# A change to a kernel

A Trainium2 kernel in raw Bass. Each change is traced through the code before it is run; then its result is given, and at the end why.

## The inputs

From the reference program:

~~~python
D_MODEL = 1024
BATCH = 1
SEQ = 256
DEPTH = 1
GRID_W = 64
EPS = 1e-6
GLA_HEADS = 4
GLA_DK = 64
GLA_DV = 128
GLA_RANK = 16
GLA_NORMALIZER = 16.0
GLA_CHUNK = 64
ATT_HEADS = 8
ATT_KV_HEADS = 2
ATT_DH = 64
Q_BLOCK = 128
ROPE_THETA = 10000.0
N_EXPERTS = 32
TOP_K = 4
D_FF = D_MODEL
SWIGLU_ALPHA = 1.702
SWIGLU_LIMIT = 7.0
EXPERT_BLOCK = 256
GLA_QK = GLA_HEADS * GLA_DK
GLA_V = GLA_HEADS * GLA_DV
ATT_Q = ATT_HEADS * ATT_DH
ATT_KV = ATT_KV_HEADS * ATT_DH
D_MIX = GLA_V + ATT_Q
IN_SPLITS = (GLA_QK, GLA_QK, GLA_V, GLA_V, GLA_RANK, GLA_RANK, ATT_Q, ATT_KV, ATT_KV)
D_IN = GLA_QK * 2 + GLA_V * 2 + GLA_RANK * 2 + ATT_Q + ATT_KV * 2
kernel_name = "hybrid_gla_axialgqa_moe_encoder"
_drawn_inputs = setup_inputs
def setup_inputs(seed: int = 0) -> dict:
    key = jax.random.key(seed)
    ks = jax.random.split(key, 20)
    f32 = jnp.float32
    L = DEPTH
    def nrm(k, shape, scale):
        return jax.random.normal(k, shape, f32) * scale
    def gain(k, shape):
        return 1.0 + 0.05 * jax.random.normal(k, shape, f32)
    return {
        "x": nrm(ks[0], (BATCH, SEQ, D_MODEL), 1.0),
        "mix_norm_g": gain(ks[1], (L, D_MODEL)),
        "w_in": nrm(ks[2], (L, D_MODEL, D_IN), D_MODEL ** -0.5),
        "w_gate_f": nrm(ks[3], (L, GLA_RANK, GLA_QK), GLA_RANK ** -0.5),
        "b_gate_f": nrm(ks[4], (L, GLA_QK), 0.1),
        "w_gate_b": nrm(ks[5], (L, GLA_RANK, GLA_QK), GLA_RANK ** -0.5),
        "b_gate_b": nrm(ks[6], (L, GLA_QK), 0.1),
        "gla_head_g": gain(ks[7], (L, GLA_DV)),
        "q_norm_g": gain(ks[8], (L, ATT_DH)),
        "k_norm_g": gain(ks[9], (L, ATT_DH)),
        "w_out": nrm(ks[10], (L, D_MIX, D_MODEL), D_MIX ** -0.5),
        "ffn_norm_g": gain(ks[11], (L, D_MODEL)),
        "w_router": nrm(ks[12], (L, D_MODEL, N_EXPERTS), D_MODEL ** -0.5),
        "b_router": nrm(ks[13], (L, N_EXPERTS), 0.01),
        "w1": nrm(ks[14], (L, N_EXPERTS, D_MODEL, 2 * D_FF), D_MODEL ** -0.5),
        "b1": nrm(ks[15], (L, N_EXPERTS, 2 * D_FF), 0.02),
        "w2": nrm(ks[16], (L, N_EXPERTS, D_FF, D_MODEL), D_FF ** -0.5),
        "b2": nrm(ks[17], (L, N_EXPERTS, D_MODEL), 0.02),
        "final_norm_g": gain(ks[18], (D_MODEL,)),
    }
def setup_inputs(seed=0):
    import zlib
    import numpy as np
    out = dict(_drawn_inputs(seed))
    spreads = {}
    factors = {'q_norm_g': 4.03, 'k_norm_g': 3.393, 'b1': 5.42, 'b2': 6.244}
    for name, (base, spread) in spreads.items():
        noise = np.random.default_rng([zlib.crc32(name.encode()), seed]).standard_normal(out[name].shape)
        drawn = base * np.exp(spread * noise) if base else spread * noise
        out[name] = __import__('jax').numpy.asarray(drawn.astype(out[name].dtype))
    for name, factor in factors.items():
        out[name] = (out[name] * factor).astype(out[name].dtype)
    return out
~~~

## The kernel

This version passes the check below. Parts that the changes do not touch are left out, as marked.

~~~python
from contextlib import ExitStack
import numpy as np
import concourse.bass as bass
from concourse import mybir
F32 = mybir.dt.float32
I32 = mybir.dt.int32
U32 = mybir.dt.uint32
BF16 = mybir.dt.bfloat16
ALU = mybir.AluOpType
ACT = mybir.ActivationFunctionType
AX = mybir.AxisListType
P = 128
SEQ = 256
TILES = SEQ // P
D = 1024
KD = D // P
EPS = 1e-6
GRID_W = 64
GLA_HEADS, DK, DV, RANK, CHUNK = 4, 64, 128, 16, 64
GLA_NORMALIZER = 16.0
CHUNKS = SEQ // CHUNK
HEADS, KV_HEADS, DH = 8, 2, 64
ROPE_THETA = 10000.0
# ... lines 24 to 29 stand in the diff
C_GV = C_GK + GLA_QK
C_GR = C_GV + GLA_V
C_ZG = C_GR + GLA_V
C_AQ = C_ZG + 2 * RANK
C_AK = C_AQ + ATT_Q
C_AV = C_AK + ATT_KV
C_FIRST = C_GV
C_TAIL = C_AQ + 6 * DH
D_IN = C_AV + ATT_KV
CAP = 64
GROUPS = P // CAP
ROUNDS = SEQ // CAP
FG = FF // GROUPS
SUB = FG // P
SLOTS = 8
SLOT = 4096
B_ROWS = PARTS * EXPERTS
CONSTS = 3 + 4
LATE = 2
SENTINEL = 3e38
WORK = 14080
EARLY = (19, 31, 49)
OUTSIDE = len(EARLY)
TURN = 1
PAIRS_FROM = 72
SOON = (0, 1, 4)
FINE = (3, 4, 5)
W1_ROWS = SLOT // (2 * FF)
W2_ROWS = SLOT // D
W1_CHUNKS = KD // W1_ROWS
W2_CHUNKS = FF // (W2_ROWS * P)
PER_EXPERT = W1_CHUNKS + W2_CHUNKS
UNROLL = 4
PER_BODY = UNROLL * PER_EXPERT
# ... lines 64 to 81 left out
    before = as_bf16_pairs(p[:, None] < p[None, :])
# ... lines 83 to 96 left out
def encoder_layer(nc, x, w_in, w_out, w_router, w1, b1, w2, b2, gate_w, columns, rows, final_g,
                  c_keep, c_front, later, split, out):
    ctx = ExitStack()
    with ctx:
        def sb(name, shape, dt=F32):
            return ctx.enter_context(nc.sbuf_tensor(name, shape, dt))[tuple(slice(None) for _ in shape)]
# ... lines 103 to 105 left out
        h = sb("h", [P, TILES, D])
        tok = sb("tok", [P, TILES, D])
# ... lines 108 to 112 left out
        biases = sb("biases", [P, D])
# ... lines 114 to 121 left out
        stat = sb("stat", [P, 144])
# ... lines 123 to 185 left out
        fin_g = ring[:, 0:D]
        w_out_att = ring[:, 6 * SLOT:7 * SLOT].rearrange("p (k n) -> p k n", n=D)
        w_out_gla = ring[:, 7 * SLOT:8 * SLOT].rearrange("p (k n) -> p k n", n=D)
        early = [work[:, KD * SEQ + i * SLOT:KD * SEQ + (i + 1) * SLOT] for i in range(OUTSIDE - 1)]
        at_split = KD * SEQ + (OUTSIDE - 1) * SLOT
        early_rows = [tok.rearrange("p t d -> p (t d)"), work[:, at_split:at_split + SLOT // W1_ROWS]]
# ... lines 192 to 196 left out
        onehot = back(TILES, CAP)
        gatedT = back(TILES, P)
        xg = back(KD * CAP)
        res = back(D // GROUPS)
        assert back.at <= KD * SEQ
        back = Carve(work, at_split + SLOT // W1_ROWS)
        at_glu = back.at
        glu = back(FG)
        lin = back(FG)
        rows_sb = glu
        part_sb = back(TILES, P)
        gateT = part_sb.rearrange("p t c -> p (t c)")
        hidT = back(SUB, P)
        left = Carve(work, at_split)(TILES, D)
        assert back.at <= WORK
        b1_wide = tok.rearrange("p t d -> p (t d)")
        hT = [turned[:, :, 0:P], Carve(work, at_glu)(KD, P)]
        ffn_pairs = sb("ffn_pairs", [P, KD])
        bank = [ctx.enter_context(nc.psum_tensor(f"bank{i}", [P, 512], F32))[:, :] for i in range(8)]
        names = """xa0_in xa1_in xb_in win0_rest_in ident_done col_in const_in late_in w_out_att_in w_out_gla_in fin_g_in b1_in b2_in pairs_in stored
            sq_done var_done rstd_done xT_ps xT_v xT_a diag_done rms_ps rms_sb pass1 pass2 pass3
            zg_tok zgT_ps zg_sb gqk_sb raw_sb raw_sq hvar_done hrstd_done rope_done wr_done
            gates_ps gates_sb gabs gln arg_done exp_done gla_ready kk_done
            gv_sb gr_sb gr_sig swish_done sg_done qkT_ps qkT_sb
            score_ps nmax_done prob_done prob_normed probT_ps probT_a probT_v attT_ps attT_sb att_used
# ... lines 222 to 230 stand in the diff
        slot_in = [sem(f"slot_in{s}") for s in range(SLOTS)]
        pair_in = [sem(f"pair_in{s}") for s in range(SLOTS // PAIR)]
        piece_in = [sem(f"piece_in{i}") for i in range(GROUPS * len(FINE))]
        early_in = [sem(f"early_in{s}") for s in range(OUTSIDE)]
        Y = (0, 1, 3, 4)
        ATT_A, ATT_B = (1, 4), (0, 3)
        RAW_PARTS = 4
        PAIR_BANKS = ((0, 1), (3, 4))
        MIX = (2, 5)
        VALUES, BACKWARD = 6, 7
        PARTS_BANK = (6, 0)
        block = ctx.enter_context(nc.Block())
        ring_chunks = [c for c in range(WRITTEN * PER_BODY) if c not in EARLY]
        def slot_of(c):
            return (c - OUTSIDE + TURN) % SLOTS
        def ring_slot(c):
            return (ring_chunks.index(c) + TURN) % SLOTS
        def earlier_halves(i):
            return sum(1 for o in SOON if o + SLOTS <= i and (o + TURN) % SLOTS == (i + TURN) % SLOTS)
        def slot(s):
            return ring[:, s * SLOT:(s + 1) * SLOT]
        def halves(tile, i):
            n = W2_ROWS // GROUPS
            return tile.rearrange("p (m r) -> p m r", r=W2_ROWS)[:, :, i * n:(i + 1) * n]
        def row_of(chunk, r, width):
            return chunk[r] if isinstance(chunk, list) else chunk[:, r * width:(r + 1) * width]
        @block.sync
        def _(sp):
            for t in range(TILES):
                sp.dma_start(h[:, t, 0:D // 2], x[t * P:(t + 1) * P, 0:D // 2]).then_inc((S.xa0_in, S.xa1_in)[t], 16)
            sp.dma_start(w_in_sb[:, 0, 0:C_FIRST], w_in[0:P, 0:C_FIRST]).then_inc(win_in[0], 16)
            sp.dma_start(w_in_sb[:, 0, C_FIRST:], w_in[0:P, C_FIRST:]).then_inc(S.win0_rest_in, 16)
            for k in range(1, KD):
                sp.dma_start(w_in_sb[:, k, :], w_in[k * P:(k + 1) * P, :]).then_inc(win_in[k], 16)
                if k == 1:
                    for t in range(TILES):
                        sp.dma_start(h[:, t, D // 2:], x[t * P:(t + 1) * P, D // 2:]).then_inc(S.xb_in, 16)
# ... lines 268 to 300 left out
            def first_ring(s):
                c = (s - TURN) % SLOTS
                load(slot(s), slot_in[s], c // PER_EXPERT, c % PER_EXPERT)
            def load_early(i):
                load(early[i], early_in[i], EARLY[i] // PER_EXPERT, EARLY[i] % PER_EXPERT)
            def load_split(i):
                e, r = divmod(EARLY[i], PER_EXPERT)
# ... lines 308 to 330 left out
            for i in range(SLOTS, len(ring_chunks)):
                c, s = ring_chunks[i], ring_slot(ring_chunks[i])
                if i - SLOTS in SOON:
                    e, r = divmod(c, PER_EXPERT)
# ... lines 335 to 338 left out
                    sp.wait_ge(S.chunk_used, ring_chunks[i - SLOTS] + 1)
                    sp.dma_start(slot(s)[:, n:SLOT], rows_of(e, r)[:, at + n:at + SLOT]).then_inc(slot_in[s], 16)
                elif c < PAIRS_FROM:
                    sp.wait_ge(S.chunk_used, ring_chunks[i - SLOTS] + 1)
                    load(slot(s), slot_in[s], c // PER_EXPERT, c % PER_EXPERT)
                elif c % PAIR == 0:
                    sp.wait_ge(S.chunk_used, ring_chunks[i - SLOTS] + PAIR)
                    load_pair(s, c // PER_EXPERT, c % PER_EXPERT)
            sp.wait_ge(S.extra_done, 1)
            rounds = sp.value_load(extra[0:1, 0:1], min_val=0, max_val=ROUNDS - 1)
            bodies = EXPERTS // UNROLL
            last = rounds * bodies + (bodies - 1)
            with sp.Fori(WRITTEN, last) as it:
                for u in range(0, PER_BODY, PAIR):
                    q, r = divmod(u, PER_EXPERT)
                    s = slot_of(u)
                    sp.wait_ge(S.chunk_used, it * PER_BODY + (u - SLOTS + PAIR))
                    load_pair(s, (it * UNROLL + q) % EXPERTS, r)
            for u in range(PER_BODY):
                q, r = divmod(u, PER_EXPERT)
                sp.wait_ge(S.chunk_used, last * PER_BODY + (u - SLOTS + 1))
# ... lines 360 to 363 left out
            final_first = (EXPERTS - 1) * PER_EXPERT
            assert slot_of(final_first) == 0
            sp.wait_ge(S.chunk_used, last * PER_BODY + (final_first % PER_BODY + 1))
            sp.dma_start(fin_g, final_g.broadcast_to([P, D])).then_inc(S.fin_g_in, 16)
            for t in range(TILES):
                if t == 0:
                    sp.wait_ge(S.fin_a, 1)
                    sp.dma_start(out[0:P, 0:512], tok[:, 0, 0:512]).then_inc(S.stored, 16)
                sp.wait_ge(S.fin_v, t + 1)
                sp.dma_start(out[t * P:(t + 1) * P, 512:D], tok[:, t, 512:D]).then_inc(S.stored, 16)
            sp.wait_ge(S.stored, 16 * 2 * TILES)
        @block.gpsimd
        def _(pool):
# ... lines 377 to 404 left out
            for t in range(TILES):
                pool.wait_ge(S.var3, t + 1)
                rsqrt(stat[:, 4 + t:5 + t], stat[:, 2 + t:3 + t], 1).then_inc(S.rstd2, 1)
        @block.scalar
        def _(act):
            act.dma_start(col, columns).then_inc(S.col_in, 16)
            act.wait_ge(S.marks, 1)
            nc.scalar.activation(stat[:, 12:13], ones[:, 0:1], ACT.Copy)
            act.wait_ge(S.col_in, 16)
            for k in (2, 3, 6, 7):
                if k == 6:
                    act.wait_ge(S.xb_in, 16 * TILES)
                    nc.scalar.activation(rot.rearrange("p a b -> p (a b)")[:, 0:D], h[:, 0, :], ACT.Square,
                                         accum_out=stat[:, 0:1]).then_inc(S.sq_done, 1)
                act.wait_ge(S.xT_ps, k // 2 + 1)
                nc.scalar.activation(turned[:, k, :], bank[7][:, (k % 2) * SEQ:(k % 2 + 1) * SEQ], ACT.Copy,
                                     scale=mix_g[:, k:k + 1]).then_inc(S.xT_a, 1)
            act.wait_ge(S.rms_ps, 1)
            nc.scalar.activation(rms, bank[6][:, 0:SEQ], ACT.Copy).then_inc(S.rms_sb, 1)
            act.wait_ge(S.rstd_done, TILES)
            def raw_out(t):
# ... lines 426 to 430 left out
                nc.scalar.activation(by_head[:, 0, :, :], a[:, 2 * RANK:2 * RANK + 4 * DH].rearrange("p (b d) -> p b d", d=DH),
                                     ACT.Copy, scale=inv).then_inc(S.raw_sb, 1)
                nc.scalar.activation(by_head[:, 1, 0:2, :], a[:, 2 * RANK + 4 * DH:2 * RANK + 6 * DH].rearrange("p (b d) -> p b d", d=DH),
                                     ACT.Copy, scale=inv).then_inc(S.raw_sb, 1)
                act.wait_ge(S.pass1, TILES + t + 1)
                nc.scalar.activation(by_head[:, 1, 2:4, :], b[:, 0:2 * DH].rearrange("p (b d) -> p b d", d=DH),
                                     ACT.Copy, scale=inv).then_inc(S.raw_sb, 1)
                nc.scalar.activation(raw[:, t, ATT_Q:QK], b[:, 2 * DH:2 * DH + ATT_KV], ACT.Copy, scale=inv).then_inc(S.raw_sb, 1)
            raw_out(0)
            raw_out(1)
            for t in range(TILES):
                nc.scalar.activation(av[:, t, :], bank[ATT_B[t]][:, 2 * DH + ATT_KV:2 * DH + 2 * ATT_KV], ACT.Copy,
                                     scale=stat[:, 4 + t:5 + t]).then_inc(S.raw_sb, 1)
            act.wait_ge(S.raw_sb, RAW_PARTS * TILES)
            nc.scalar.activation(sq, raw, ACT.Square).then_inc(S.raw_sq, 1)
# ... lines 446 to 448 left out
            nc.scalar.activation(gA, gA, ACT.Exp, scale=-1.0).then_inc(S.gabs, 1)
# ... lines 450 to 452 left out
            nc.scalar.activation(gX, gA, ACT.Exp, scale=1.0 / GLA_NORMALIZER).then_inc(S.exp_done, 1)
            act.wait_ge(S.exp_done, 1)
            nc.scalar.activation(gA, gA, ACT.Exp, scale=-1.0 / GLA_NORMALIZER).then_inc(S.exp_done, 1)
            act.wait_ge(S.pass2, KD)
            act.wait_ge(S.hvar_done, 1)
            for t in range(TILES):
                nc.scalar.activation(gv[:, t, :], bank[6 + t][:, :], ACT.Copy, scale=stat[:, 4 + t:5 + t]).then_inc(S.gv_sb, 1)
            def gate_out():
                act.wait_ge(S.pass3, KD)
                for t in range(TILES):
                    nc.scalar.activation(sg[:, t, :], bank[MIX[t]][:, :], ACT.Copy, scale=stat[:, 4 + t:5 + t]).then_inc(S.gr_sb, 1)
            def attended(j):
                act.wait_ge(S.attT_ps, 2 * j + 2)
                nc.scalar.activation(turned[:, 4 + 2 * j:6 + 2 * j, :], bank[VALUES][:, :].rearrange("p (b t) -> p b t", t=SEQ),
                                     ACT.Copy).then_inc(S.attT_sb, 1)
            def weights_out(i):
# ... lines 469 to 471 left out
                nc.scalar.activation(probT[:, 0, :], bank[PAIR_BANKS[i % 2][0]][:, :], ACT.Copy).then_inc(S.probT_a, 1)
            def gla_scores(pair):
                act.wait_ge(S.mix_ps, pair + 1)
                nc.scalar.activation(mix[2 * pair], bank[MIX[0]][:, :], ACT.Copy).then_inc(S.mix_a, 1)
            for i in range(ATT_PAIRS):
# ... lines 477 to 489 left out
                if i == 0:
                    act.wait_ge(S.arg_done, 2)
                    nc.scalar.activation(gB, gB, ACT.Exp, scale=1.0 / GLA_NORMALIZER).then_inc(S.exp_done, 1)
                    nc.scalar.activation(gM, gM, ACT.Exp, scale=1.0 / GLA_NORMALIZER).then_inc(S.exp_done, 1)
# ... lines 494 to 501 left out
            for t in range(TILES):
                nc.scalar.activation(tok[:, t, GLA_V:D], sg[:, t, :], ACT.Sigmoid).then_inc(S.gr_sig, 1)
            act.wait_ge(S.ogla_ps, 2)
            for t in range(TILES):
                nc.scalar.activation(tok[:, t, 0:GLA_V], bank[MIX[t]][:, :], ACT.Square).then_inc(S.ogla_sq, 1)
            act.wait_ge(S.glaT_ps, 2)
            nc.scalar.activation(turned[:, 0:4, P:SEQ], bank[7][:, :].rearrange("p (k t) -> p k t", t=P),
                                 ACT.Copy).then_inc(S.glaT_a, 1)
            def square(t, nb):
                act.wait_ge(S.h_done, 2 * t + nb + 1)
                if t > 0:
                    act.wait_ge(S.hsq, nb + 1)
                cols = slice(nb * 512, (nb + 1) * 512)
                nc.scalar.activation(bank[MIX[nb]][:, :], h[:, t, cols], ACT.Square,
                                     accum_out=stat[:, 8 + 2 * t + nb:9 + 2 * t + nb]).then_inc(S.hsq, 1)
            def turned_out(t, half, b):
                act.wait_ge(S.hT_ps, 2 * t + half + 1)
                nc.scalar.activation(hT[t][:, half * 4:half * 4 + 4, :],
                                     bank[b][:, :].rearrange("p (k t) -> p k t", t=P), ACT.Copy).then_inc(S.hT_a, 1)
            def router_parts(t):
                act.wait_ge(S.parts_ps, t + 1)
                nc.scalar.activation(part_sb[:, t, :], bank[PARTS_BANK[t]][:, 0:P], ACT.Copy).then_inc(S.part_sb_done, 1)
# ... lines 524 to 535 left out
            act.wait_ge(S.gathered, 1)
            nc.scalar.activation(rows_sb[:, SEQ:2 * SEQ], bank[6][:, 0:SEQ], ACT.Copy).then_inc(S.rows_done, 1)
            def rows_out(n):
                act.wait_ge(S.gathered, n + 1)
                act.wait_ge(S.hid_ready, n)
                nc.scalar.activation(rows_sb, bank[6][:, :], ACT.Copy).then_inc(S.rows_done, 1)
            def expert(n):
                act.wait_ge(S.glu_ready, n + 1)
                nc.scalar.activation(bank[2][:, :], glu, ACT.Sigmoid, scale=ALPHA).then_inc(S.sig_ready, 1)
                rows_out(n + 1)
                act.wait_ge(S.hidT_ps, n + 1)
                nc.scalar.activation(hidT, bank[5][:, :].rearrange("p (s q) -> p s q", q=P), ACT.Copy)\
                    .then_inc(S.hidT_sb, 1)
                act.wait_ge(S.gatedT_ps, n + 1)
                nc.scalar.activation(gatedT, bank[7][:, 0:SEQ].rearrange("p (t q) -> p t q", q=P), ACT.Copy)\
                    .then_inc(S.gatedT_sb, 1)
                act.wait_ge(S.chunk_used, (n + 1) * PER_EXPERT)
                nc.scalar.activation(res, bank[6][:, :], ACT.Copy).then_inc(S.res_ready, 1)
            for n in range(UNROLL):
                expert(n)
            bodies = EXPERTS // UNROLL
            act.wait_ge(S.extra_done, 1)
            rounds = act.value_load(extra[0:1, 0:1], min_val=0, max_val=ROUNDS - 1)
            with act.Fori(1, rounds * bodies + (bodies - 1)) as it:
                for q in range(UNROLL):
                    expert(it * UNROLL + q)
            final = rounds * EXPERTS + (EXPERTS - 1)
            for q in range(UNROLL - 1):
                expert(rounds * EXPERTS + (EXPERTS - UNROLL + q))
            for i in range(GROUPS):
                act.wait_ge(S.glu_ready, final + (i + 1))
                nc.scalar.activation(halves(bank[2][:, :], i), halves(glu, i), ACT.Sigmoid, scale=ALPHA).then_inc(S.sig_ready, 1)
                act.wait_ge(S.hidT_ps, final + (i + 1))
                nc.scalar.activation(hidT[:, 2 * i:2 * i + 2, :], bank[(6, 2)[i]][:, 0:SEQ].rearrange("p (r q) -> p r q", q=P), ACT.Copy)\
                    .then_inc(S.hidT_sb, 1)
            act.wait_ge(S.gatedT_ps, final + 1)
# ... lines 572 to 588 stand in the diff
                nc.scalar.activation(tok[:, t, 0:512], tok[:, t, 0:512], ACT.Copy, scale=stat[:, 4 + t:5 + t]).then_inc(S.fin_a, 1)
            act.wait_ge(S.fin_a, TILES)
            act.dma_start(out[P:SEQ, 0:512], tok[:, 1, 0:512]).then_inc(S.stored, 16)
        @block.vector
        def _(dve):
            steps = [0]
            def step(ins):
                steps[0] += 1
                ins.then_inc(S.dve_step, 1)
                dve.wait_ge(S.dve_step, steps[0])
            def mean_eps(out_, in_, n):
                return nc.vector.tensor_scalar(out_, in_, 1.0 / n, EPS, ALU.mult, ALU.add)
            dve.wait_ge(S.col_in, 16)
            def x_out(k):
                dve.wait_ge(S.xT_ps, k // 2 + 1)
                nc.vector.tensor_scalar(turned[:, k, :], bank[6][:, (k % 2) * SEQ:(k % 2 + 1) * SEQ], mix_g[:, k:k + 1], None,
                                        ALU.mult).then_inc(S.xT_v, 1)
            x_out(0)
            x_out(1)
            dve.wait_ge(S.xb_in, 16 * TILES)
            step(nc.vector.scalar_tensor_tensor(swp.rearrange("p a b -> p (a b)")[:, 0:D], h[:, 1, :], 1.0, h[:, 1, :],
                                                ALU.mult, ALU.mult, accum_out=stat[:, 1:2]))
            x_out(4)
            x_out(5)
            dve.wait_ge(S.sq_done, 1)
            for t in range(TILES):
                mean_eps(stat[:, 2 + t:3 + t], stat[:, t:t + 1], D).then_inc(S.var_done, 1)
# ... lines 616 to 620 left out
            def part_of(i, n=1):
                rows_ = slice(i * EXPERTS, (i + n) * EXPERTS)
                return nc.vector.tensor_copy(b1_parts[rows_, :], b1_wide[rows_, :])
            def rest_of(i):
                rows_ = slice(i * EXPERTS, (i + 1) * EXPERTS)
# ... lines 626 to 635 left out
            for i, g in enumerate((q_g, k_g)):
                scale = DH ** -0.5 if i == 0 else 1.0
                for t in range(TILES):
                    nc.vector.scalar_tensor_tensor(tab[:, i, 0, t * DH:(t + 1) * DH], cos[:, t, :], scale, g,
                                                   ALU.mult, ALU.mult)
                    gs = g.rearrange("p (a f d) -> p a f d", a=2, f=2)
                    for f in range(2):
                        last = nc.vector.scalar_tensor_tensor(
                            tab[:, i, 1, t * DH:(t + 1) * DH].rearrange("p (a f d) -> p a f d", a=2, f=2)[:, :, f, :],
                            sin[:, t, :].rearrange("p (a f d) -> p a f d", a=2, f=2)[:, :, f, :], scale,
# ... lines 646 to 672 left out
            for i, scale in enumerate((DK ** -0.5, 1.0)):
                nc.vector.scalar_tensor_tensor(gqk[:, i, :].rearrange("p (g t) -> p g t", g=2),
                                               bank[MIX[i]][:, :].rearrange("p (g t) -> p g t", g=2), scale, rms2,
                                               ALU.mult, ALU.mult).then_inc(S.gqk_sb, 1)
            dve.wait_ge(S.raw_sq, 1)
            step(nc.vector.tensor_reduce(stat[:, 28:48], sq.rearrange("p t (h d) -> p (t h) d", d=DH), AX.X, ALU.add))
            mean_eps(stat[:, 8:28], stat[:, 28:48], DH).then_inc(S.hvar_done, 1)
# ... lines 680 to 685 left out
            for g in range(4):
                nc.vector.tensor_scalar(gM[:, g, :], bank[Y[g]][:, 0:SEQ], gate_b[:, g:g + 1], None, ALU.add).then_inc(S.gates_sb, 1)
            dve.wait_ge(S.dve_step, steps[0])
            step(nc.vector.tensor_tensor(rot, rot, swp, ALU.add))
# ... lines 690 to 697 left out
            nc.vector.tensor_tensor_scan(flat[1][:, 0:half], keep, flat[0][:, 0:half], 0.0, ALU.mult, ALU.add)
# ... lines 699 to 703 left out
            step(nc.vector.tensor_tensor_scan(flat[1][:, 2 * half - 1:half - 1:-1], keep, flat[0][:, 2 * half - 1:half - 1:-1],
                                              0.0, ALU.mult, ALU.add))
# ... lines 706 to 775 left out
            def gla_scores(pair):
# ... lines 777 to 779 left out
                for head in range(2):
                    blocks = mix[2 * pair + head].rearrange("p (s c i) -> p s c i", s=TILES, i=CHUNK)
                    for odd in range(2):
                        rows_ = slice(odd * CHUNK, (odd + 1) * CHUNK)
# ... lines 784 to 808 left out
            for t in range(TILES):
                dve.wait_ge(S.gr_sig, t + 1)
                nc.vector.tensor_tensor(sg[:, t, :], sg[:, t, :], tok[:, t, GLA_V:D], ALU.mult).then_inc(S.swish_done, 1)
            dve.wait_ge(S.ogla_sq, TILES)
            g8 = tok[:, :, 0:GLA_V].rearrange("p t (h d) -> p t h d", d=DV)
            for t in range(TILES):
                last = nc.vector.tensor_reduce(stat[:, 56 + 4 * t:60 + 4 * t], g8[:, t, :, :], AX.X, ALU.add)
            step(last)
            mean_eps(stat[:, 48:56], stat[:, 56:64], DV).then_inc(S.ogla_var, 1)
# ... lines 818 to 824 left out
            for t in range(TILES):
                nc.vector.tensor_tensor(tok[:, t, 0:GLA_V], tok[:, t, 0:GLA_V], sg[:, t, :], ALU.mult)\
# ... lines 827 to 829 left out
            def bias_select(n):
                nc.vector.tensor_scalar(sel, slots[0:B_ROWS, 0:CAP], 0.0, pick[0:B_ROWS, bass.ds(n, 1)], ALU.mult, ALU.add)\
                    .then_inc(S.sel_ready, 1)
            def add_h(t, nb):
                dve.wait_ge(S.h_ps, 2 * t + nb + 1)
                cols = slice(nb * 512, (nb + 1) * 512)
                nc.vector.tensor_tensor(h[:, t, cols], bank[Y[2 * t + nb]][:, :], h[:, t, cols], ALU.add).then_inc(S.h_done, 1)
# ... lines 837 to 840 left out
            def mean_square(t):
                dve.wait_ge(S.hsq, 2 * t + 2)
                step(mean_eps(stat[:, t:t + 1], stat[:, 8 + 2 * t:9 + 2 * t], D))
                nc.vector.scalar_tensor_tensor(stat[:, 2 + t:3 + t], stat[:, 9 + 2 * t:10 + 2 * t], 1.0 / D, stat[:, t:t + 1],
                                               ALU.mult, ALU.add).then_inc(S.var2, 1)
            def choose(t):
                dve.wait_ge(S.logit_ps, t + 1)
                dve.wait_ge(S.rstd2, t + 1)
                step(nc.vector.scalar_tensor_tensor(logit[:, t, 0:EXPERTS], bank[PARTS_BANK[t]][:, SEQ:SEQ + EXPERTS],
                                                    stat[:, 4 + t:5 + t], router_b, ALU.mult, ALU.add))
# ... lines 851 to 868 left out
            def first_mask(t):
                dve.wait_ge(S.rank_ps, t + 1)
                step(nc.vector.scalar_tensor_tensor(rank_t[:, t, 0:EXPERTS], bank[(1, 7)[t]][:, 0:EXPERTS], 1.0, chosen[:, t, :],
                                                    ALU.add, ALU.mult))
                nc.vector.tensor_scalar(onehot[:, t, :], slots[:, 0:CAP], rank_t[:, t, 0:1], stat[:, 4 + t:5 + t],
                                        ALU.is_equal, ALU.mult)\
                    .then_inc((S.onehot_first, S.onehot_ready)[t], 1)
            def tables():
                dve.wait_ge(S.wexp_done, TILES)
                step(nc.vector.tensor_tensor(weight, weight, chosen, ALU.mult))
                step(nc.vector.tensor_reduce(stat[:, 8:10], weight, AX.X, ALU.add))
# ... lines 880 to 887 left out
            def later_rounds():
                nc.vector.memset(rank_t[:, :, ROUNDS * EXPERTS:], 0.0)
                for r in range(1, ROUNDS):
                    last = nc.vector.tensor_scalar(rank_t[:, :, r * EXPERTS:(r + 1) * EXPERTS], rank_t[:, :, 0:EXPERTS], -1.0 * CAP * r,
                                                   None, ALU.add)
# ... lines 893 to 898 left out
                step(nc.vector.tensor_reduce(stat[0:1, 16:17], stat[0:1, 13:12 + ROUNDS], AX.X, ALU.add))
                nc.vector.tensor_copy(extra[0:1, 0:1], stat[0:1, 16:17]).then_inc(S.extra_done, 1)
            def gather_mask(n):
# ... lines 902 to 904 left out
                last.then_inc(S.onehot_ready, 1)
            def gathered_out(n):
                dve.wait_ge(S.turned_ps, n + 1)
                nc.vector.tensor_tensor(xg.rearrange("p (h r c) -> p h r c", h=GROUPS, c=CAP),
                                        bank[2][:, :].rearrange("p (r h c) -> p h r c", h=GROUPS, c=CAP),
                                        ffn_pairs.rearrange("p (h r o) -> p h r o", h=GROUPS, o=1).broadcast_to([P, GROUPS, W1_RUN, CAP]),
                                        ALU.mult).then_inc(S.xg_ready, 1)
            def half_rows_out():
                dve.wait_ge(S.half_gathered, 1)
                nc.vector.tensor_copy(rows_sb[:, 0:SEQ], bank[3][:, 0:SEQ]).then_inc(S.half_rows, 1)
            def half_out(half, b):
                n = KD // 2
                runs = W1_RUN // GROUPS
                dve.wait_ge((S.half_turned, S.turned_ps)[half], 1)
                nc.vector.tensor_tensor(xg[:, half * n * CAP:(half + 1) * n * CAP].rearrange("p (j r c) -> p j r c", j=GROUPS, c=CAP),
                                        bank[b][:, SEQ:2 * SEQ].rearrange("p (r j c) -> p j r c", j=GROUPS, c=CAP),
                                        ffn_pairs[:, half * n:(half + 1) * n].rearrange("p (j r o) -> p j r o", j=GROUPS, o=1)
                                        .broadcast_to([P, GROUPS, runs, CAP]), ALU.mult).then_inc((S.half_xg, S.xg_ready)[half], 1)
            def expert(n):
# ... lines 924 to 928 left out
                dve.wait_ge(S.gathered, n + 1)
                gather_mask(n + 1)
                dve.wait_ge(S.chunk_used, n * PER_EXPERT + W1_CHUNKS)
                nc.vector.tensor_scalar(glu, bank[2][:, :], LIMIT, None, ALU.min).then_inc(S.glu_ready, 1)
                nc.vector.tensor_scalar(lin, bank[5][:, :], LIMIT, -LIMIT, ALU.min, ALU.max).then_inc(S.dve_step, 1)
                dve.wait_ge(S.dve_step, n * 2 + (base + 1))
                nc.vector.scalar_tensor_tensor(lin, lin, 1.0, glu, ALU.add, ALU.mult).then_inc(S.dve_step, 1)
                dve.wait_ge(S.dve_step, n * 2 + (base + 2))
                dve.wait_ge(S.sig_ready, n + 1)
                nc.vector.tensor_tensor(lin, lin, bank[2][:, :], ALU.mult).then_inc(S.hid_ready, 1)
# ... lines 939 to 947 left out
            dve.wait_ge(S.gateT_ps, 1)
            nc.vector.tensor_copy(gateT[B_ROWS:P, :], bank[7][B_ROWS:P, 0:SEQ]).then_inc(S.gateT_sb, 1)
            base = steps[0]
            for n in range(UNROLL):
                expert(n)
            bodies = EXPERTS // UNROLL
            dve.wait_ge(S.extra_done, 1)
            rounds = dve.value_load(extra[0:1, 0:1], min_val=0, max_val=ROUNDS - 1)
            with dve.Fori(1, rounds * bodies + (bodies - 1)) as it:
                for q in range(UNROLL):
                    expert(it * UNROLL + q)
            final = rounds * EXPERTS + (EXPERTS - 1)
            for q in range(UNROLL - 1):
                expert(rounds * EXPERTS + (EXPERTS - UNROLL + q))
            dve.wait_ge(S.gatedT_ps, final)
            for t in range(TILES):
                last = nc.vector.tensor_scalar(gated[:, t, :], slots, rank_t[:, t, bass.ds(final, 1)],
                                               gate_t[:, t, bass.ds(final, 1)], ALU.is_equal, ALU.mult)
            last.then_inc(S.gated_ready, 1)
            dve.wait_ge(S.chunk_used, final * PER_EXPERT + W1_CHUNKS)
            for i in range(GROUPS):
                lin_i = halves(lin, i)
                nc.vector.tensor_scalar(halves(glu, i), halves(bank[2][:, :], i), LIMIT, None, ALU.min).then_inc(S.glu_ready, 1)
                nc.vector.tensor_scalar(lin_i, halves(bank[5][:, :], i), LIMIT, -LIMIT, ALU.min, ALU.max).then_inc(S.dve_step, 1)
                dve.wait_ge(S.dve_step, final * 2 + (base + 2 * i + 1))
                nc.vector.scalar_tensor_tensor(lin_i, lin_i, 1.0, halves(glu, i), ALU.add, ALU.mult).then_inc(S.dve_step, 1)
# ... lines 974 to 1000 stand in the diff
        @block.tensor
        def _(pe):
            mm = nc.tensor.matmul
            def warm(n):
                for _ in range(n):
                    mm(bank[0][:, 0:P], ones, ones, start=True, stop=True)
            pe.wait_ge(S.marks, 1)
            warm(7)
            pe.wait_ge(S.ident_done, 1)
            def turn_x(pair, t):
                for k in (2 * pair, 2 * pair + 1):
                    o = (k % 2) * SEQ + t * P
                    last = nc.tensor.transpose(bank[6 + pair % 2][:, o:o + P], h[:, t, k * P:(k + 1) * P], ident)
                if t == TILES - 1:
                    last.then_inc(S.xT_ps, 1)
            for t in range(TILES):
                pe.wait_ge((S.xa0_in, S.xa1_in)[t], 16)
                for pair in range(2):
                    turn_x(pair, t)
            warm(1)
            def turn_rest():
                pe.wait_ge(S.xb_in, 16 * TILES)
                for pair in range(2, KD // 2):
                    pe.wait_ge(S.xT_v if pair == 2 else S.xT_a, 2)
                    for t in range(TILES):
# ... lines 1026 to 1066 left out
            def gates():
# ... lines 1068 to 1070 left out
                for g in range(4):
                    low = slice(g * 2 * RANK, (g + 1) * 2 * RANK)
                    last = mm(bank[Y[g]][:, 0:SEQ], wg[low, :], zg[low, :], start=True, stop=True)
# ... lines 1074 to 1103 left out
            def scores(i):
# ... lines 1105 to 1109 left out
                for t in range(TILES):
                    for kv in range(KV_HEADS):
                        rows_ = slice(kv * DH, (kv + 1) * DH)
# ... lines 1113 to 1139 left out
            def head_rows(odd):
                return slice(odd * DK, (odd + 1) * DK)
# ... lines 1142 to 1178 left out
            def out_att(t, ks):
                for k in ks:
                    for nb in range(2):
                        last = mm(bank[Y[2 * t + nb]][:, :], xT(4 + k, t), w_out_att[:, k, nb * 512:(nb + 1) * 512],
# ... lines 1183 to 1214 left out
            def turn_heads(k0, done):
                for t, b in enumerate((6, 7)):
                    for k in range(4):
                        last = nc.tensor.transpose(bank[b][:, k * P:(k + 1) * P], tok[:, t, (k0 + k) * P:(k0 + k + 1) * P], ident)
# ... lines 1219 to 1241 left out
            def out_gla(t, nb, ks):
                for k in ks:
                    last = mm(bank[Y[2 * t + nb]][:, :], xT(k, t), w_out_gla[:, k, nb * 512:(nb + 1) * 512],
# ... lines 1245 to 1292 left out
            def add_row(i):
                t, nb = divmod(i, 2)
# ... lines 1295 to 1297 left out
                mm(bank[Y[i]][:, :], gateT[B_ROWS:P, t * P:(t + 1) * P], b2_sb[:, nb * 512:(nb + 1) * 512],
                   start=False, stop=False, skip_group_check=True)
            RUNS = W1_RUN // GROUPS
            def first_gather(half, t):
                if half == 0 and t == 0:
                    keep_busy(4)
                pe.wait_ge((S.onehot_first, S.onehot_ready)[t], 1)
# ... lines 1305 to 1307 left out
                if t == 1:
                    last.then_inc((S.half_gathered, S.gathered)[half], 1)
            def turn_first(half):
                pe.wait_ge((S.half_rows, S.rows_done)[half], 1)
                apart = rows_sb[:, half * RUNS * P:(half + 1) * RUNS * P].rearrange("p (m r) -> p m r", r=RUNS)
                for r in range(RUNS):
                    last = nc.tensor.transpose(bank[(3, 6)[half]][:, (RUNS + r) * P:(RUNS + r + 1) * P], apart[:, :, r], ident)
                last.then_inc((S.half_turned, S.turned_ps)[half], 1)
            def gather(n):
                pe.wait_ge(S.onehot_ready, n + 1)
                pe.wait_ge(S.xg_ready, n)
                if not isinstance(n, int) or n >= 2:
                    pe.wait_ge(S.res_ready, n - 1)
                for t in range(TILES):
                    for j in range(GROUPS):
                        last = mm(bank[6][j * CAP:(j + 1) * CAP, :], onehot[:, t, :], h[:, t, j * 512:(j + 1) * 512],
                                  start=t == 0, stop=t == TILES - 1, skip_group_check=True)
                last.then_inc(S.gathered, 1)
            def turn_rows(n):
                pe.wait_ge(S.rows_done, n + 1)
                apart = rows_sb.rearrange("p (m r) -> p m r", r=W1_RUN)
                for r in range(W1_RUN):
                    last = nc.tensor.transpose(bank[2][:, r * P:(r + 1) * P], apart[:, :, r], ident)
                last.then_inc(S.turned_ps, 1)
            def add_h(i):
                t, nb = divmod(i, 2)
                mm(bank[Y[i]][:, :], ident, h[:, t, nb * 512:(nb + 1) * 512], start=False, stop=False, skip_group_check=True)
            def combine(i, start=False, stop=False):
# ... lines 1336 to 1343 stand in the diff
                u = q * PER_EXPERT + r
                if isinstance(it, int):
                    c = it * PER_BODY + u
                    if c in EARLY:
                        i = EARLY.index(c)
                        pe.wait_ge(early_in[i], 16 if i < OUTSIDE - 1 else 16 * W1_ROWS)
                        return early[i] if i < OUTSIDE - 1 else early_rows
                    s = ring_slot(c)
                    if c < PAIRS_FROM:
                        pe.wait_ge(slot_in[s], (ring_chunks.index(c) // SLOTS + 1 + earlier_halves(ring_chunks.index(c))) * 16)
                    elif r % PAIR == 0:
                        pe.wait_ge(pair_in[s // PAIR], ((c - PAIRS_FROM) // SLOTS + 1) * 16)
                    return slot(s)
                s = slot_of(u)
                if final_body:
                    singles = (PAIRS_FROM - 1 - OUTSIDE - (s - TURN) % SLOTS) // SLOTS + 1
                    singles += sum(1 for o in SOON if (o + TURN) % SLOTS == s)
                    pe.wait_ge(slot_in[s], (singles + nth_in_body(u)) * 16)
                elif r % PAIR == 0:
                    pe.wait_ge(pair_in[s // PAIR], (it * LOADS_PER_BODY + (nth_in_body(u) - PAIRS_FROM // SLOTS)) * 16)
                return slot(s)
            def slot_for(q, r):
                return slot(slot_of(q * PER_EXPERT + r))
            def last_hidden(n, q):
                def turn(i):
                    pe.wait_ge(S.hid_ready, n + (i + 1))
# ... lines 1370 to 1373 left out
                def second_layer(s, r):
                    chunk = slot_for(q, W1_CHUNKS + s)
                    for j in range(GROUPS):
                        last = mm(bank[6][j * CAP:(j + 1) * CAP, :], hidT[:, r, s * CAP:(s + 1) * CAP],
                                  row_of(chunk, r, D)[:, j * 512:(j + 1) * 512], start=s == 0 and r == 0,
# ... lines 1379 to 1386 left out
                for s in range(W2_CHUNKS):
# ... lines 1388 to 1394 left out
                    last.then_inc(S.chunk_used, 1)
            def expert(n, q, it, first=False, second=False, rows=None, final=False, final_body=False):
                if first:
                    pe.wait_ge(S.half_xg, 1)
                else:
                    start_hidden(n)
                    pe.wait_ge(S.xg_ready, n + 1)
                for c in range(W1_CHUNKS):
                    if first and c == W1_CHUNKS // 2:
                        pe.wait_ge(S.xg_ready, 1)
                    fine = final and c in FINE
# ... lines 1406 to 1417 left out
                    last.then_inc(S.chunk_used, 1)
# ... lines 1419 to 1424 left out
                if not final:
                    gather(n + 1)
                if not first:
                    pe.wait_ge(S.res_ready, n)
# ... lines 1429 to 1432 left out
                if final:
                    last_hidden(n, q)
                    return
                pe.wait_ge(S.hid_ready, n + 1)
# ... lines 1437 to 1448 left out
                turn_rows(n + 1)
                pe.wait_ge(S.hidT_sb, n + 1)
                for s in range(W2_CHUNKS):
                    chunk = loaded(q, W1_CHUNKS + s, it, final_body)
                    for r in range(W2_ROWS):
                        for j in range(GROUPS):
                            last = mm(bank[6][j * CAP:(j + 1) * CAP, :], hidT[:, r, s * CAP:(s + 1) * CAP],
                                      row_of(chunk, r, D)[:, j * 512:(j + 1) * 512], start=s == 0 and r == 0,
                                      stop=s == W2_CHUNKS - 1 and r == W2_ROWS - 1, skip_group_check=True)
                        if first and W1_CHUNKS + s in SOON and r == W2_ROWS // 2 - 1:
                            last.then_inc(S.half_used, 1)
                    last.then_inc(S.chunk_used, 1)
            first_gather(0, 0)
            first_gather(0, 1)
            first_gather(1, 0)
            turn_first(0)
            first_gather(1, 1)
            for n in range(WRITTEN * UNROLL):
                expert(n, n % UNROLL, n // UNROLL, first=n == 0, second=n == 1,
                       rows=add_row if n == BIAS_AT else add_h if n == RESIDUAL_AT else None)
            bodies = EXPERTS // UNROLL
            pe.wait_ge(S.extra_done, 1)
            rounds = pe.value_load(extra[0:1, 0:1], min_val=0, max_val=ROUNDS - 1)
            with pe.Fori(WRITTEN, rounds * bodies + (bodies - 1)) as it:
                for q in range(UNROLL):
                    expert(it * UNROLL + q, q, it)
# ... lines 1475 to 1481 stand in the diff
           w_out, ffn_norm_g, w_router, b_router, w1, b1, w2, b2, final_norm_g):
    import concourse.bacc as bacc
    from concourse.bass_utils import run_bass_kernel_spmd
    def by_partition(v):
        return np.asarray(v).reshape(-1, P).T
    gate_w = np.zeros((2 * RANK, 2 * GLA_QK), np.float32)
    gate_w[0:RANK, 0:GLA_QK] = np.asarray(w_gate_f)[0]
    gate_w[RANK:, GLA_QK:] = np.asarray(w_gate_b)[0]
    columns = np.concatenate([by_partition(v) for v in (mix_norm_g, ffn_norm_g, b_gate_f, b_gate_b)], 1)
    rows = np.concatenate([np.asarray(v).reshape(-1) for v in (q_norm_g, k_norm_g, gla_head_g, b_router)])
    consts = {k: np.concatenate(v, 1).astype(np.float32) for k, v in shape_constants().items()}
    i = np.arange(P)
    arrays = {
        "x": np.asarray(x)[0],
        "w_in": np.asarray(w_in)[0],
        "w_out": np.asarray(w_out)[0],
        "w_router": np.asarray(w_router)[0].reshape(KD, P, EXPERTS).transpose(1, 0, 2).reshape(P, KD * EXPERTS),
        "w1": np.asarray(w1)[0],
        "b1": np.asarray(b1)[0],
        "w2": np.asarray(w2)[0],
        "b2": np.asarray(b2)[0],
        "gate_w": gate_w,
        "columns": columns,
        "rows": np.broadcast_to(rows, (P, rows.size)),
        "final_g": np.asarray(final_norm_g)[None, :],
        "c_keep": consts["c_keep"],
# ... lines 1508 to 1517 left out
    aps["out"] = nc.dram_tensor("out_dram", (SEQ, D), F32, kind="ExternalOutput").ap()
    encoder_layer(nc, **aps)
    r = run_bass_kernel_spmd(nc, [feeds], core_ids=[0])
    return r.results[0]["out_dram"].reshape(1, SEQ, D)
~~~

## The check

Each version is built for the chip and then run in the instruction-level simulator with its race detector on. The run must end, and the outputs must be finite and agree with the reference within bounds. A version can fail by a data race, a semaphore race, a deadlock, NaN or inf, wrong values, a read of memory that it has not written, or a refusal by the build. The simulator fills memory that was never written with NaN and refuses most reads of bytes that still belong to an earlier tile.

## Change 1, to the kernel above

~~~diff
--- before.py
+++ after.py
@@ -24,6 +24,7 @@
 EXPERTS, TOP_K, FF = 32, 4, 1024
 PARTS = 3
 ALPHA, LIMIT = 1.702, 7.0
+ROOT_SHARE = D ** -0.5
 GLA_QK, GLA_V, ATT_Q, ATT_KV = GLA_HEADS * DK, GLA_HEADS * DV, HEADS * DH, KV_HEADS * DH
 C_GQ = 0
 C_GK = C_GQ + GLA_QK
@@ -222,9 +223,9 @@
             backward_ps mix_ps mix_a mix_done ogla_ps ogla_sq ogla_var ogla_rstd ogla_sb
             glaT_ps glaT_v glaT_a h_ps h_done hsq var2 rstd2 hT_ps hT_v hT_a
             parts_ps part_sb_done logit_ps top_done wexp_done chosen_done rank_ps count_ps tables_done gateT_ps gateT_sb extra_done
-            onehot_ready onehot_first half_gathered half_rows half_turned half_xg gathered rows_done turned_ps xg_ready glu_ready sig_ready hid_ready combined
+            onehot_ready onehot_first half_gathered half_rows half_turned half_xg gathered rows_done turned_ps xg_ready glu_ready sig_ready hid_ready
             half_used gated_ready gatedT_ps gatedT_sb hidT_ps hidT_sb res_ready chunk_used
-            y_gained ysq ysum var3 fin_a fin_v
+            y_gained ysq var3 fin_a fin_v tail_ps
             dve_step pool_step b1_split marks sel_ready""".split()
         S = type("Semaphores", (), {n: sem(n) for n in names})
         win_in = [sem(f"win_in{k}") for k in range(KD)]
@@ -572,17 +573,14 @@
             nc.scalar.activation(gatedT, bank[7][:, 0:SEQ].rearrange("p (t q) -> p t q", q=P), ACT.Copy)\
                 .then_inc(S.gatedT_sb, 1)
             act.wait_ge(S.chunk_used, (final + 1) * PER_EXPERT)
-            nc.scalar.activation(res, bank[6][:, :], ACT.Copy).then_inc(S.res_ready, 1)
+            nc.scalar.activation(res[:, 0:256], bank[6][:, 0:256], ACT.Copy).then_inc(S.res_ready, 1)
             def square_y(i):
                 t, nb = divmod(i, 2)
-                nc.scalar.activation(left[:, t, nb * 512:(nb + 1) * 512], bank[Y[i]][:, :], ACT.Square,
+                act.wait_ge(S.tail_ps, i + 1)
+                nc.scalar.activation(left[:, t, nb * 512:(nb + 1) * 512], bank[Y[i]][:, :], ACT.Square, scale=ROOT_SHARE,
                                      accum_out=stat[:, 8 + i:9 + i]).then_inc(S.ysq, 1)
-            act.wait_ge(S.combined, rounds * (TILES * EXPERTS) + (TILES * (EXPERTS - 1) + 1))
-            square_y(0)
-            square_y(1)
-            act.wait_ge(S.combined, rounds * (TILES * EXPERTS) + (TILES * (EXPERTS - 1) + 2))
-            square_y(2)
-            square_y(3)
+            for i in range(4):
+                square_y(i)
             for t in range(TILES):
                 act.wait_ge(S.rstd2, TILES + t + 1)
                 act.wait_ge(S.y_gained, t + 1)
@@ -974,27 +972,23 @@
                 dve.wait_ge(S.dve_step, final * 2 + (base + 2 * i + 2))
                 dve.wait_ge(S.sig_ready, final + (i + 1))
                 nc.vector.tensor_tensor(lin_i, lin_i, halves(bank[2][:, :], i), ALU.mult).then_inc(S.hid_ready, 1)
-            def gained(t, nb):
-                cols = slice(nb * 512, (nb + 1) * 512)
-                nc.vector.tensor_tensor(tok[:, t, cols], bank[Y[2 * t + nb]][:, :], fin_g[:, cols], ALU.mult).then_inc(S.y_gained, 1)
+            dve.wait_ge(S.fin_g_in, 16)
+            dve.wait_ge(S.chunk_used, (final + 1) * PER_EXPERT)
+            nc.vector.tensor_copy(res[:, 256:512], bank[6][:, 256:512]).then_inc(S.res_ready, 1)
+            def weighted(t):
+                dve.wait_ge(S.tail_ps, 2 * t + 1)
+                nc.vector.tensor_tensor(tok[:, t, 0:512], bank[Y[2 * t]][:, :], fin_g[:, 0:512], ALU.mult).then_inc(S.y_gained, 1)
             def mean_y(t):
-                nc.vector.tensor_tensor(stat[:, t:t + 1], stat[:, 8 + 2 * t:9 + 2 * t], stat[:, 9 + 2 * t:10 + 2 * t], ALU.add)\
-                    .then_inc(S.ysum, 1)
-                dve.wait_ge(S.ysum, t + 1)
-                mean_eps(stat[:, 2 + t:3 + t], stat[:, t:t + 1], D).then_inc(S.var3, 1)
+                dve.wait_ge(S.ysq, 2 * t + 2)
+                nc.vector.tensor_scalar(stat[:, 2 + t:3 + t], stat[:, 8 + 2 * t:9 + 2 * t], stat[:, 9 + 2 * t:10 + 2 * t], EPS,
+                                        ALU.add, ALU.add).then_inc(S.var3, 1)
             def scaled(t):
                 dve.wait_ge(S.rstd2, TILES + t + 1)
                 nc.vector.scalar_tensor_tensor(tok[:, t, 512:D], bank[Y[2 * t + 1]][:, :], stat[:, 4 + t:5 + t], fin_g[:, 512:D],
                                                ALU.mult, ALU.mult).then_inc(S.fin_v, 1)
-            dve.wait_ge(S.fin_g_in, 16)
-            dve.wait_ge(S.combined, rounds * (TILES * EXPERTS) + (TILES * (EXPERTS - 1) + 1))
-            dve.wait_ge(S.ysq, 1)
-            gained(0, 0)
-            dve.wait_ge(S.ysq, 2)
+            weighted(0)
+            weighted(1)
             mean_y(0)
-            dve.wait_ge(S.ysq, 3)
-            gained(1, 0)
-            dve.wait_ge(S.ysq, 4)
             mean_y(1)
             scaled(0)
             scaled(1)
@@ -1336,8 +1330,8 @@
                 t, j = divmod(i, 2)
                 last = mm(bank[Y[i]][:, :], gatedT[j * CAP:(j + 1) * CAP, t, :], res[j * CAP:(j + 1) * CAP, :],
                           start=start, stop=stop, skip_group_check=True)
-                if j == 1:
-                    last.then_inc(S.combined, 1)
+                if stop:
+                    last.then_inc(S.tail_ps, 1)
             def nth_in_body(u):
                 return u // SLOTS + 1
             def loaded(q, r, it, final_body):
@@ -1475,7 +1469,7 @@
             for q in range(UNROLL):
                 expert(rounds * EXPERTS + (EXPERTS - UNROLL + q), q, rounds * bodies + (bodies - 1),
                        final=q == UNROLL - 1, final_body=True)
-            pe.wait_ge(S.res_ready, rounds * EXPERTS + EXPERTS)
+            pe.wait_ge(S.res_ready, rounds * EXPERTS + EXPERTS + 1)
             for i in range(4):
                 combine(i, stop=True)
 def kernel(x, mix_norm_g, w_in, w_gate_f, b_gate_f, w_gate_b, b_gate_b, gla_head_g, q_norm_g, k_norm_g,
~~~

### Trace

1. The diff, hunk by hunk.
- Constants: adds `ROOT_SHARE = D ** -0.5`.
- Semaphore names: removes `combined` and `ysum`, adds `tail_ps`.
- ScalarE tail: the final copy of `bank[6]` into `res` shrinks to columns 0:256. `square_y(i)` now waits `tail_ps >= i + 1` and scales by `ROOT_SHARE`. The `combined` waits go. Touches `bank[6]`, banks Y = (0, 1, 3, 4), `left`, `stat[:, 8:12]`, `ysq`.
- VectorE tail: a new copy of `bank[6][:, 256:512]` into `res[:, 256:512]` that increments `res_ready`. `gained` becomes `weighted(t)`, waiting `tail_ps >= 2t + 1`. `mean_y` becomes one `tensor_scalar`. The waits `ysq >= 1` and `ysq >= 3` before the bank reads go.
- TensorE `combine`: increments `tail_ps` when `stop` is true, in place of `combined` when `j == 1`.
- TensorE tail: the `res_ready` wait rises by 1.

2. Semaphore names. The `combined` waits on ScalarE and VectorE and its increment on TensorE are all removed in the diff, as are the `ysum` increment and wait. Whether a left-out line (for example lines 1429 to 1432) still names `S.combined` is not shown. `tail_ps` is incremented only under `if stop`. The printed call with `stop=True` is the final loop `for i in range(4): combine(i, stop=True)`, which gives values 1, 2, 3, 4. The waits ask for at most 4, so they can be met.

3. The `res_ready` count, with rounds = 0 and final = 31. ScalarE's `expert(n)` increments once for n = 0 to 30, giving 31. The final ScalarE copy adds 1 and the new VectorE copy adds 1, for a total of 33. TensorE waits `rounds * EXPERTS + EXPERTS + 1` = 33, so both halves of `res` are written before the final `combine`. For rounds = 1, final = 63, the total is 63 + 2 = 65 and the wait is 32 + 32 + 1 = 65.

Can VectorE's increment falsely meet an earlier wait? The last earlier one is `pe.wait_ge(S.res_ready, n)` with n = 31, inside the final expert and before `last_hidden`. VectorE's copy waits `chunk_used >= (final + 1) * PER_EXPERT`, which `last_hidden`'s matmuls raise after that wait. The increment therefore follows TensorE's wait and cannot stand in for a ScalarE one.

4. The two copies out of `bank[6]`. The constants give W1_ROWS = 4096 / 2048 = 2, W1_CHUNKS = 4, W2_ROWS = 4, W2_CHUNKS = 1024 / 512 = 2, so PER_EXPERT = 6. Both engines wait for `chunk_used >= 192`:
- ScalarE: `act.wait_ge(S.chunk_used, (final + 1) * PER_EXPERT)`, then reads `bank[6][:, 0:256]`.
- VectorE: `dve.wait_ge(S.chunk_used, (final + 1) * PER_EXPERT)`, then reads `bank[6][:, 256:512]`.

Each read follows TensorE's last write to the bank. Is one read ordered against the other? ScalarE's instructions before its copy wait on `glu_ready`, `hidT_ps`, `gatedT_ps` and `chunk_used`. VectorE's wait on `gatedT_ps`, `dve_step`, `sig_ready`, `fin_g_in` and `chunk_used`. The last `sig_ready` increment comes from a ScalarE instruction ahead of its copy, so it says nothing about the copy. Neither engine waits on `res_ready`. Both are released by the same matmul increment and read all 128 partitions, hence all four quadrants, of one bank.

The Trainium skill, PSUM — Partial Sum Buffer, states that two different engines on one bank and quadrant at once raise a collision error. It includes ScalarE reading with VectorE reading, also at disjoint columns, and colliding readers mostly get wrong data. Splitting by columns does not separate the two copies. This is an unordered PSUM bank conflict on bank 6.

5. Who writes `res` and who read it before? The earlier readers are the `combine` matmuls for expert 30, issued on TensorE in the left-out lines 1429 to 1432. Any matmul issued ahead of `last_hidden` is complete at `chunk_used` 192, since the Trainium skill, TensorE: Matmul & The Clock Gate, says matmuls complete in program order. The two writers cover columns 0:256 and 256:512 of a 512-wide fp32 tile, disjoint and complete. No fault on the SBUF side.

6. The Y banks after `combine`. TensorE writes banks 0, 1, 3, 4 in turn and raises `tail_ps` to 1, 2, 3, 4.
- ScalarE: `square_y(0)` waits 1 and reads bank 0, `square_y(1)` waits 2 and reads bank 1, `square_y(2)` waits 3 and reads bank 3, `square_y(3)` waits 4 and reads bank 4.
- VectorE: `weighted(0)` waits 1 and reads bank 0, `weighted(1)` waits 3 and reads bank 3.

Against TensorE each read is sound: the bank read is finished and later matmuls go to other banks. Between the two readers, the old code had `dve.wait_ge(S.ysq, 1)` before `gained(0, 0)` and `dve.wait_ge(S.ysq, 3)` before `gained(1, 0)`. Those lines held VectorE off a bank until ScalarE's square of it had completed. Both are gone. Now `square_y(0)` and `weighted(0)` start on the same value `tail_ps >= 1` and read the same bytes of bank 0. Likewise `square_y(2)` and `weighted(1)` share bank 3 at `tail_ps >= 3`. These are a second and a third conflict of the kind in step 4.

7. `scaled(t)` reads banks 1 and 4. `mean_y(0)` waits `ysq >= 2` and `mean_y(1)` waits `ysq >= 4`, both ahead of `scaled(0)` on VectorE's queue. By then ScalarE's four squares are complete, so these reads are clear of ScalarE and of TensorE.

8. Arithmetic. An activation computes func(scale · in + bias), so each element gives (y / 32)² = y² / 1024. The two accumulators sum to the mean square, and `tensor_scalar(..., stat[:, 9 + 2t], EPS, ALU.add, ALU.add)` adds them and EPS. This equals the old `mean_eps` of the sum. The operands are a [P, 1] fp32 SBUF input, a [P, 1] fp32 pointer scalar on the same partitions and an immediate, a mix like the `tensor_scalar` in `bias_select`. The columns `stat[:, 8 + 2t]` and `stat[:, 9 + 2t]` are written by `square_y` before `ysq >= 2t + 2`.

9. Remaining counts. `y_gained` reaches 1 and 2 from `weighted`, matching `act.wait_ge(S.y_gained, t + 1)`. `var3` reaches 1 and 2 for GpSimd's `rsqrt`. Does moving `dve.wait_ge(S.fin_g_in, 16)` ahead of the new copy make a cycle? The `fin_g` load waits `chunk_used >= last * PER_BODY + (186 % 24 + 1)` = 7 · 24 + 19 = 187, which does not depend on the final `res_ready`. No deadlock follows.

10. Weighing. Counts, values and operands hold. Three pairs of ScalarE and VectorE reads of one PSUM bank have no semaphore between them: bank 6 first in program order, then banks 0 and 3. The missing order holds on every schedule, and each pair is released by a single increment. The removed `ysq` waits were the lines that kept the latter two pairs apart. The remaining doubt is whether the detector reports a read against a read, on which the Trainium skill does not speak. The forecast is a PSUM bank conflict, met first at the split copy out of `bank[6]`.

Verdict before the run: it fails with a data race (chance of passing: 30 in 100).

### Result

The version failed with a data race.

~~~text
PsumBankConflict: PSUM bank conflict (core 0): Activation READ(bank6) and the earlier DVE READ(bank6) both use PSUM bank 6, partitions 0-31, and nothing orders them: the earlier instruction is DVE instruction #509 and engine Activation is only synchronized with DVE instructions through #508.
Prior Instruction I-1788 : DVE TensorCopy wait:S[chunk_used]>=R[DVE_tmp_1785] out=[dt.float32@work_set+1776:[[14080, 128], [1, 256]]] in=[dt.float32@bank6_set+256:[[512, 128], [1, 256]]]  update:S[res_ready]++1
Current Instruction I-873 : ACT Activation wait:S[chunk_used]>=R[Activation_tmp_870] out=[dt.float32@work_set+1520:[[14080, 128], [1, 256]]] in=[dt.float32@bank6_set:[[512, 128], [1, 256]], 0, 1, 0] func=ActivationFunctionType.Copy  update:S[res_ready]++1
~~~

## Trying a fix

Step 4 found it: I-873 (Activation) and I-1788 (DVE) copy columns of bank6 on the same partitions, ordered only through DVE #508, not #509. Splitting by `CAP` partitions separates quadrants. Step 6's pairs on banks 0 and 3 need their `ysq` waits back.

~~~diff
--- before.py
+++ after.py
@@ -574,5 +574,5 @@
                 .then_inc(S.gatedT_sb, 1)
             act.wait_ge(S.chunk_used, (final + 1) * PER_EXPERT)
-            nc.scalar.activation(res[:, 0:256], bank[6][:, 0:256], ACT.Copy).then_inc(S.res_ready, 1)
+            nc.scalar.activation(res[0:CAP, :], bank[6][0:CAP, :], ACT.Copy).then_inc(S.res_ready, 1)
             def square_y(i):
                 t, nb = divmod(i, 2)
@@ -975,7 +975,8 @@
             dve.wait_ge(S.fin_g_in, 16)
             dve.wait_ge(S.chunk_used, (final + 1) * PER_EXPERT)
-            nc.vector.tensor_copy(res[:, 256:512], bank[6][:, 256:512]).then_inc(S.res_ready, 1)
+            nc.vector.tensor_copy(res[CAP:P, :], bank[6][CAP:P, :]).then_inc(S.res_ready, 1)
             def weighted(t):
                 dve.wait_ge(S.tail_ps, 2 * t + 1)
+                dve.wait_ge(S.ysq, 2 * t + 1)
                 nc.vector.tensor_tensor(tok[:, t, 0:512], bank[Y[2 * t]][:, :], fin_g[:, 0:512], ALU.mult).then_inc(S.y_gained, 1)
             def mean_y(t):
~~~

Partitions 0 to 63 and 64 to 127 of bank 6 share no quadrant, and together the copies still fill `res`, with `res_ready` reaching 33. `ysq >= 1` and `ysq >= 3` place both `weighted` reads after the squares of banks 0 and 3. The squares wait only on `tail_ps`, so no cycle arises. The remaining risks are a check that ignores quadrants and a semaphore fault hidden by the first stop. Chance of passing: 90 in 100.

The patched version passed the check.

The run confirms that splitting `bank[6]` at partition 64 leaves no reported conflict; the patched version was not run on a chip. The patch cures the fault and keeps the two-engine copy. It gives up the overlap of `weighted` with the squares of banks 0 and 3, and no run tested that hunk alone. `weighted(1)` now holds `mean_y(0)` until `ysq >= 3`, although it needs 2; calling `mean_y(0)` first would mend that.

## Why change 1 failed

The rule comes from the Trainium skill, PSUM — Partial Sum Buffer: two engines on one bank and 32-partition quadrant at once collide, read against read and at disjoint columns too. Before the change ScalarE alone made this copy, and the `ysq` waits kept VectorE behind its squares. A chip could be harmed too, if the reads overlap in time: that page reports status 1004 and mostly wrong data for colliding readers.

The trace in hindsight. The forecast was right, and step 4 decided it. The message settles the doubt of step 10: the detector reports a read against a read, at disjoint columns. The conflicts of step 6 on banks 0 and 3 were not reached by the failing run; the patched version does not have them, since `weighted` waits on `ysq` for 1 and 3. Step 5 rested on left-out lines for the earlier `combine` calls, step 2 on them for other uses of `combined` and `stop=True`, and step 3 for the increments inside `last_hidden`.

To carry over. When a PSUM evacuation is split between ScalarE and VectorE, or a wait between two readers is replaced by a shared wait on the producer, check that a semaphore, or a chain of them through a third engine, orders the two engines wherever they share a bank and quadrant. Disjoint columns and read-only access do not separate them; disjoint quadrants do.
